# A change to a kernel

A Trainium2 kernel in raw Bass for eight cores. Each change is traced through the code before it is run; then its result is given, and at the end why.

## The inputs

From the reference program:

~~~python
D_MODEL = 1024
BATCH = 8
SEQ = 2048
DEPTH = 2
SG_WIDTH = D_MODEL // 2
SG_CHUNK = 128
SG_GROUPS = 4
CV_WIDTH = D_MODEL // 2
CV_KERNEL = 31
HEAD_DIM = 64
N_Q_HEADS = D_MODEL // 2 // HEAD_DIM
N_KV_HEADS = N_Q_HEADS // 4
Q_WIDTH = N_Q_HEADS * HEAD_DIM
KV_WIDTH = N_KV_HEADS * HEAD_DIM
WINDOW = 128
ROPE_THETA = 10000.0
SC_WIDTH = D_MODEL // 2
SC_KERNEL = 3
N_BRANCH = 4
BRANCH_WIDTH = D_MODEL // 2
D_FF = -(-8 * D_MODEL // (3 * 256)) * 256
EPS = 1e-6
_PROJ_WIDTHS = (2 * SG_WIDTH, 2 * CV_WIDTH, Q_WIDTH, KV_WIDTH, KV_WIDTH, 3 * SC_WIDTH, N_BRANCH * D_MODEL)
PROJ_WIDTH = sum(_PROJ_WIDTHS)
PROJ_SPLITS = tuple(sum(_PROJ_WIDTHS[:i + 1]) for i in range(len(_PROJ_WIDTHS) - 1))
kernel_name = "hybrid_gated_four_mixer_block"
def setup_inputs(seed: int = 0) -> dict:
    key = jax.random.key(seed)
    ks = jax.random.split(key, 24)
    f32 = jnp.float32
    nrm = lambda k, shape, scale: jax.random.normal(k, shape, f32) * scale
    gain = lambda k, shape: 1.0 + 0.02 * jax.random.normal(k, shape, f32)
    return {
        "x": nrm(ks[0], (BATCH, SEQ, D_MODEL), 1.0),
        "norm_mix": gain(ks[1], (DEPTH, D_MODEL)),
        "w_in": nrm(ks[2], (DEPTH, D_MODEL, PROJ_WIDTH), D_MODEL ** -0.5),
        "sg_ln_g": gain(ks[3], (DEPTH, SG_WIDTH)),
        "sg_ln_b": nrm(ks[4], (DEPTH, SG_WIDTH), 0.02),
        "sg_w": nrm(ks[5], (DEPTH, SG_GROUPS, SG_CHUNK, SG_CHUNK), SG_CHUNK ** -0.5),
        "sg_b": 1.0 + nrm(ks[6], (DEPTH, SG_GROUPS, SG_CHUNK), 0.1),
        "cv_w": nrm(ks[7], (DEPTH, CV_KERNEL, CV_WIDTH), CV_KERNEL ** -0.5),
        "cv_b": nrm(ks[8], (DEPTH, CV_WIDTH), 0.02),
        "cv_ln_g": gain(ks[9], (DEPTH, CV_WIDTH)),
        "cv_ln_b": nrm(ks[10], (DEPTH, CV_WIDTH), 0.02),
        "attn_sinks": nrm(ks[11], (DEPTH, N_Q_HEADS), 1.0),
        "sc_w": nrm(ks[12], (DEPTH, SC_KERNEL, SC_WIDTH), SC_KERNEL ** -0.5),
        "w_branch": nrm(ks[13], (DEPTH, N_BRANCH, BRANCH_WIDTH, D_MODEL), BRANCH_WIDTH ** -0.5),
        "w_out": nrm(ks[14], (DEPTH, D_MODEL, D_MODEL), 0.5 * D_MODEL ** -0.5),
        "norm_ffn": gain(ks[15], (DEPTH, D_MODEL)),
        "w_gate_up": nrm(ks[16], (DEPTH, D_MODEL, 2 * D_FF), D_MODEL ** -0.5),
        "w_down": nrm(ks[17], (DEPTH, D_FF, D_MODEL), D_FF ** -0.5),
        "norm_final": gain(ks[18], (D_MODEL,)),
    }
~~~

## The kernel

This version passes the check below. Parts that the changes do not touch are left out, as marked.

~~~python
import contextlib
import itertools
import numpy as np
import concourse.bass as bass
import concourse.mybir as mybir
from concourse.bass_utils import run_bass_kernel_spmd
F32 = mybir.dt.float32
BF16 = mybir.dt.bfloat16
AF = mybir.ActivationFunctionType
ALU = mybir.AluOpType
AX = mybir.AxisListType
D = 1024
S = 2048
NB = 512
HT = 1024
# ... lines 16 to 20 left out
SM_NMIX, SM_NFFN, SM_SGG, SM_SGB, SM_CVB, SM_CVG, SM_CVLB, SM_SINK, SM_SCW, SM_CVW, SM_N = 0, 8, 16, 20, 24, 28, 32, 36, 44, 56, 180
C_ID, C_M01, C_NF, C_ROT, C_HOT, C_BAND, C_N = 0, 128, 256, 264, 392, 456, 648
# ... lines 23 to 77 left out
    small = np.zeros((len(layers), 128, SM_N), f)
# ... lines 79 to 140 left out
        self.at = {}
# ... lines 142 to 150 left out
        self.at[event] = self.count[name]
        return self.sem(event[0]), n
    def done(self, *event):
        return self.step(1, event)
    def landed(self, *event):
        return self.step(16, event)
    def ev(self, *event):
        return self.sem(event[0]), 1 if self.known is None else self.known[event]
# ... lines 159 to 164 left out
        self.place = {}
    def take(self, key, freed):
        i = self.used % self.n
        self.used += 1
        before = self.free[i]
        self.free[i] = freed
        self.place[key] = i
        return i, before
    def at(self, key):
        return 0 if self.known is None else self.known[key]
# ... lines 175 to 185 left out
    for H in range(NP):
# ... lines 187 to 240 left out
def _program(nc, known):
    st = contextlib.ExitStack()
    L = Ledger(nc, st, known and known[0])
    done, landed, ev = L.done, L.landed, L.ev
    def dram(name, shape, kind="ExternalInput"):
        return nc.dram_tensor(name, list(shape), F32, kind=kind).ap()
    x_d = dram("x", [D, S])
# ... lines 248 to 256 left out
    consts_d = dram("consts", [128, C_N])
# ... lines 258 to 266 left out
    def view(off, shape, dtype):
        size = int(np.prod(shape)) * (4 if dtype == F32 else 2)
        flat = sb[:, off // 4:(off + size + 3) // 4]
        return shaped(flat if dtype == F32 else flat.bitcast(dtype), shape)
    def bank(i, shape=(NB,), dtype=F32):
        flat = ps[:, i * 512:(i + 1) * 512]
        if dtype == BF16:
            flat = flat.bitcast(BF16)
        return shaped(flat[:, 0:int(np.prod(shape))], shape)
    top = [0]
    def room(nbytes):
        at = top[0]
# ... lines 279 to 281 left out
    identb = view(room(256), (128,), BF16)
    onesb = view(room(256), (128,), BF16)
# ... lines 284 to 287 left out
    m01b = view(room(256), (128,), BF16)
# ... lines 289 to 303 left out
    XNO = [room(16384) for _ in range(2)]
    XN = [view(o, (8, HT), BF16) for o in XNO]
    R1 = room(22 * 2048)
    gT = view(R1, (22, HT), BF16)
    yA = view(R1, (4, HT), BF16)
    yAt = view(R1 + 8192, (4, HT), BF16)
    yD = view(R1 + 16384, (4, HT), BF16)
    MG = R1 + 24576
    mergedT = view(MG, (8, HT), BF16)
    ROPE = [[view(o + i * 4096, (HT,), F32) for i in range(2)] for o in (XCUR, R1 + 8192)]
    PU = [view(MG + r * 1536, (2, 2, 192), BF16) for r in range(4)]
    PT = [view(MG + 6144 + r * 1536, (6, 128), BF16) for r in range(4)]
    VP = [view(MG + 12288 + r * 2304, (9, 128), BF16) for r in range(2)]
    diag = [view((MG, XNO[1])[i // 2] + i % 2 * 7936, (31, 128), BF16) for i in range(4)]
# ... lines 318 to 324 stand in the diff
    xs = view(XS0, (8, NB), F32)
    xs0 = view(R1, (8, NB), F32)
    xs1 = [view(o, (4, NB), F32) for o in (R1, R1 + 16384)]
# ... lines 328 to 333 left out
    rs = [view(room(2048), (NB,), F32) for _ in range(2)]
    HB = [view(room(1024), (NB,), BF16) for _ in range(5)]
# ... lines 336 to 338 left out
    banks = Ring(8, places and places["banks"])
    fa = Ring(4, places and places["fa"])
    fd = Ring(4, places and places["fd"])
    hb = Ring(5, places and places["hb"])
    qt = Ring(2, places and places["qt"])
    rings = {"banks": banks, "fa": fa, "fd": fd, "hb": hb, "qt": qt}
    plan = _weight_plan()
    def weight(H, name):
        return W[plan[(H, name)][0]]
# ... lines 348 to 351 left out
    def sm_of(H):
        return smalls[lay(H)]
    def first(H):
# ... lines 355 to 363 stand in the diff
    def att_shape(H, t, e):
        if lone(H, t):
            return ((64, 128), (128, 64))[e]
        return 192, 0
    FIN = ((6, 7), (4, 5), (0, 1), (2, 3))
    AHEAD = (2, 0, 0, -4)
    def pe_program():
        pe = nc.tensor
        def take(key, freed):
            i, before = banks.take(key, freed)
            if before is not None:
                pe.wait_ge(*ev(*before))
            return i
        def dense(out, w, width, lo, rhs, nk=8):
            for k in range(nk):
                ins = pe.matmul(out, lhsT=w[:, k * width + lo:k * width + lo + 128], rhs=rhs(k), start=k == 0, stop=k == nk - 1)
            return ins
        def xr(H, b):
            return lambda k: XN[H % 2][:, k, cols(b)]
        def norm1(H, b):
            p = take(("n1", H, b), ("n1_ln", H, b))
            pe.wait_ge(*ev("n1_a", H, b))
# ... lines 386 to 395 stand in the diff
            g = take(("glu_g", H, c, b), ("glu_s", H, c, b))
            for k in range(8):
                if ready is not None:
                    pe.wait_ge(*ev("n1_x", H, ready, k))
                ins = pe.matmul(bank(g), lhsT=w[:, o + k * 256 + 128:o + k * 256 + 256], rhs=XN[H % 2][:, k, cols(b)], start=k == 0, stop=k == 7)
            ins.then_inc(*done("glu_g", H, c, b))
            a = take(("glu_a", H, c, b), ("glu_y", H, c, b))
            dense(bank(a), w[:, o:o + 2048], 256, 0, xr(H, b)).then_inc(*done("glu_a", H, c, b))
        def conv(c, b, k0, k1):
            if k0 == 0:
                pe.wait_ge(*ev("glu_y", 0, c, b))
# ... lines 407 to 409 left out
            for k in range(k0, k1):
                ins = pe.matmul(p, lhsT=diag[c][:, k, :], rhs=yglu[:, c, b * NB + k:b * NB + k + NB], start=k == 0, stop=k == 30)
            if k1 == 31:
                ins.then_inc(*done("cv_mm", c, b))
# ... lines 414 to 423 left out
        def short(H, c, b):
            w = weight(H, "sc%d" % c)
            if b == 0:
                pe.wait_ge(*w_ev(H, "sc%d" % c))
            p = take(("sc_c", H, c, b), ("sc_cg", H, c, b))
            dense(bank(p), w, 384, 0, xr(H, b)).then_inc(*done("sc_c", H, c, b))
            p = take(("sc_h", H, c, b), ("sc_pr", H, c, b))
            dense(bank(p), w, 384, 128, xr(H, b)).then_inc(*done("sc_h", H, c, b))
            p = take(("sc_b", H, c, b), ("sc_y", H, c, b))
            dense(bank(p), w, 384, 256, xr(H, b)).then_inc(*done("sc_b", H, c, b))
# ... lines 434 to 442 left out
        def values(H, b):
            w = weight(H, "kv")
            p = bank(take(("v", H, b), ("v_cp", H, b)), (4, 128))
            for ti in range(4):
                o = b * NB + ti * 128
                for k in range(8):
                    ins = pe.matmul(p[:, ti, :], lhsT=XN[H % 2][:, k, o:o + 128], rhs=w[:, k * 256 + 128:k * 256 + 256], start=k == 0, stop=k == 7)
# ... lines 450 to 464 left out
        def gate_v(H, ti):
            w = weight(H, "gv")
            if ti == 0:
                pe.wait_ge(*w_ev(H, "gv"))
            p = bank(take(("gv", H, ti), ("gv_g", H, ti)))
            for k in range(8):
                ins = pe.matmul(p, lhsT=XN[H % 2][:, k, ti * 128:(ti + 1) * 128], rhs=w[:, k * 512:(k + 1) * 512], start=k == 0, stop=k == 7)
            ins.then_inc(*done("gv_mm", H, ti))
        def mix(H, g, b):
            p = bank(take(("mix", H, g, b), ("mix_t", H, g, b)), (4, 128))
            if g == 0:
                pe.wait_ge(*ev("gv_v", H, b * 4 + 3))
            for i in range(4):
                ins = pe.matmul(p[:, i, :], lhsT=vhat[:, b * 4 + i, g * 128:(g + 1) * 128], rhs=wtril[:, g, :], start=True, stop=True)
            ins.then_inc(*done("mix_mm", H, g, b))
        def scores(H, t):
# ... lines 481 to 483 left out
            for e in range(2):
# ... lines 485 to 490 left out
                for q in range(2):
                    ins = pe.matmul(p[:, q, :], lhsT=qa[hh][:, q, i, :, :].rearrange("p g t -> p (g t)"), rhs=kv, start=True, stop=True)
                ins.then_inc(*done("att_s", H, t, e))
        def turns(H, t):
# ... lines 495 to 497 left out
            for s in range(1 if lone(H, t) else 0, 3):
                for q in range(2):
                    ins = pe.transpose(out=p[:, 2 * s + q, :], in_=pu[:, q, s * 128:(s + 1) * 128], identity=identb)
            ins.then_inc(*done("att_t", H, t))
        def weighted(H, t):
# ... lines 503 to 507 left out
            for e in range(2):
# ... lines 509 to 512 left out
                for i, (v, s) in enumerate(terms):
                    for q in range(2):
                        o = p[q * 64:(q + 1) * 64, e, :, :].rearrange("p g t -> p (g t)")
                        ins = pe.matmul(o, lhsT=v, rhs=pt[:, 2 * s + q, :], start=i == 0, stop=i == len(terms) - 1)
            ins.then_inc(*done("att_o", H, t))
        def attend(H, s):
            if 0 <= s - 2 < 16:
                weighted(H, s - 2)
            if 0 <= s - 1 < 16:
                turns(H, s - 1)
            if s < 16:
                scores(H, s)
# ... lines 525 to 565 left out
        def up(H, f, b, ready=False):
# ... lines 567 to 571 left out
            for k in range(8):
                if ready:
                    pe.wait_ge(*ev("n2_x", H, b, k))
                ins = pe.matmul(bank(g), lhsT=w[:, k * 512 + o:k * 512 + o + 128], rhs=XN[H % 2][:, k, cols(b)], start=k == 0, stop=k == 7)
# ... lines 576 to 586 left out
        def channel_norm(H, b):
# ... lines 588 to 592 left out
            dense(bank(p), onesb, 0, 0, lambda c: yC[:, c, cols(b)], 4).then_inc(*done("cl_1", H, b))
            p = take(("cl_2", H, b), ("cl_var", H, b))
            pe.wait_ge(*ev("cl_a", H, b))
            pe.matmul(bank(p), lhsT=onesb, rhs=SA[b], start=True, stop=False)
            pe.wait_ge(*ev("cl_sq", H, b, 3))
            pe.matmul(bank(p), lhsT=onesb, rhs=HB[hb.at(("cl", H, b, 3))], start=False, stop=True).then_inc(*done("cl_2", H, b))
        def norm_out(H, i, n):
            p = bank(take(("ny", H, i), ("ny_ln", H, i)), (n,))
            pe.wait_ge(*ev("yp_a" if H == 2 else "ny_a", H, i))
            pe.matmul(p, lhsT=onesb, rhs=SA[i % 2][:, 0:n], start=True, stop=False)
            pe.wait_ge(*ev("ny_sq", H, i, 7))
            pe.matmul(p, lhsT=onesb, rhs=HB[hb.at(("ny", H, i, 7))][:, 0:n], start=False, stop=True).then_inc(*done("ny_mm", H, i))
        def begin():
            pe.wait_ge(*ev("ones"))
# ... lines 607 to 615 stand in the diff
                if i < 2:
                    for k in range(4 * i, 4 * i + 4):
                        norm1_part(1, k)
# ... lines 619 to 629 left out
        def mixers(H):
# ... lines 631 to 646 left out
            for i in range(12):
                if 0 <= i + AHEAD[H] < 8:
                    gate_u(H, i + AHEAD[H])
                if i < 8:
# ... lines 651 to 675 stand in the diff
                        merge(H, j, b, ni)
                    attend(H, 2 * j + b + 1)
        def tail(H):
            last_gate(H, 0, 0)
            last_gate(H, 0, 1)
            attend(H, 17)
# ... lines 682 to 747 left out
        for H in range(NP):
# ... lines 749 to 754 left out
    def act_program():
        ac = nc.scalar
# ... lines 757 to 761 left out
        def fresh(key, freed):
            i, before = fa.take(key, freed)
# ... lines 764 to 766 left out
        def fresh_half(key, freed):
            i, before = hb.take(key, freed)
            if before is not None:
                ac.wait_ge(*ev(*before))
            return HB[i]
        def inverse_root(name, H, i, r, p, scale):
            tables(LOGEXP)
            ac.activation(out=r, in_=p, func=AF.Ln, bias=epst, scale=scale).then_inc(*done(name + "_ln", H, i))
# ... lines 775 to 793 stand in the diff
            s = fresh_half(("n2", H, b, k), freed)
            ac.activation(out=s, in_=xcur[:, k, cols(b)], func=AF.Square).then_inc(*done("n2_sq", H, b, k))
        def n2_root(H, b):
            ac.wait_ge(*ev("n2_mm", H, b))
            inverse_root("n2", H, b, rs[b], bank(banks.at(("n2", H, b))), 1.0 / D)
        def glu(H, c, b):
            tables(EXPS, GELUS, SILUS)
            ac.wait_ge(*ev("glu_g", H, c, b))
            s = fresh(("glu", H, c, b), ("glu_y", H, c, b))
            ac.activation(out=s, in_=bank(banks.at(("glu_g", H, c, b))), func=AF.Tanh, scale=0.5).then_inc(*done("glu_s", H, c, b))
        def conv_out(c, b):
            ac.wait_ge(*ev("cv_mm", c, b))
            ac.activation(out=yC[:, c, cols(b)], in_=bank(banks.at(("cv", c, b))), func=AF.Identity,
                          bias=smalls[0][:, SM_CVB + c:SM_CVB + c + 1], scale=0.5).then_inc(*done("cv_y", c, b))
        def conv_done(H, c):
# ... lines 809 to 822 stand in the diff
            ac.copy(out=s, in_=bank(banks.at(("k", H, b)))).then_inc(*done("k_b", H, b))
        def query(H, i):
            ac.wait_ge(*ev("q_mm", H, i))
            s = fresh_half(("q", H, i), ("q_rot", H, i))
            ac.copy(out=s, in_=bank(banks.at(("q", H, i)))).then_inc(*done("q_b", H, i))
# ... lines 828 to 844 left out
        def gate_v(H, ti):
            tables(GELUS)
            ac.wait_ge(*ev("gv_mm", H, ti))
            s = fresh(("gv", H, ti), ("gv_v", H, ti))
            ac.activation(out=s, in_=bank(banks.at(("gv", H, ti))), func=AF.Gelu).then_inc(*done("gv_g", H, ti))
# ... lines 850 to 868 left out
        def soft(H, t, e):
            tables(EXPS, LOGEXP)
            a = ast[:, t % 6, :]
            nk, lo = att_shape(H, t, e)
# ... lines 873 to 877 left out
            for q in range(2):
                g = e * 2 + q
                ins = ac.activation(out=PU[t % 4][:, q, e, lo:lo + nk], in_=p[:, q, :], func=AF.Exp, bias=a[:, 4 + g:5 + g], scale=0.125,
# ... lines 881 to 904 left out
        def up(H, f, b):
# ... lines 906 to 908 left out
            ac.activation(out=s, in_=bank(banks.at(("up_g", H, f, b))), func=AF.Silu).then_inc(*done("up_s", H, f, b))
        def ny_square(H, i, j):
            if H == 2:
                n, c0, at = NB, i * NB, i * NB
                freed = ("yp_d", H, i, max(j, 1)) if j < 6 else (("yp_a", H, i) if j == 6 else ("ny_mm", H, i))
            else:
                n, c0 = 256, i * 256
                at = c0 if i == 3 and j >= 4 else i // 2 * NB
# ... lines 917 to 919 left out
            ac.activation(out=s, in_=xcur[:, j, c0:c0 + n], func=AF.Square).then_inc(*done("ny_sq", H, i, j))
        def ny_root(H, i):
            n = NB if H == 2 else 256
            r = rs[i] if H == 2 else rs[i // 2][:, i % 2 * 256:i % 2 * 256 + 256]
# ... lines 924 to 936 stand in the diff
            for k in range(8):
                n1_square(0, 1, k)
            n1_root(0, 1)
# ... lines 940 to 957 left out
            channel_square(0, 1, 1)
            for c in (2, 3):
# ... lines 960 to 969 stand in the diff
                key(H, 1)
                channel_out(H, 1)
# ... lines 972 to 981 left out
            for i in range(12):
                if 0 <= i + AHEAD[H] < 8:
# ... lines 984 to 1004 stand in the diff
                    attended(H, u - 1)
                turned(H, u)
# ... lines 1007 to 1113 left out
        for H in range(NP):
# ... lines 1115 to 1120 left out
    def dve_program():
        ve = nc.vector
        tap = [None]
        def fresh(key, freed):
            i, before = fd.take(key, freed)
# ... lines 1126 to 1128 left out
        def stt(out, in0, scalar, in1, op0, op1):
            return ve.scalar_tensor_tensor(out=out, in0=in0, scalar=scalar, in1=in1, op0=op0, op1=op1)
        def tt(out, in0, in1, op):
            return ve.tensor_tensor(out=out, in0=in0, in1=in1, op=op)
        def setup():
# ... lines 1134 to 1148 stand in the diff
        def diagonal(c):
            if c == 0:
                ve.wait_ge(*ev("const", 0))
            idb = identb.rearrange("p (o t) -> p o t", o=1).to_broadcast([128, 31, 128])
            cw = smalls[0][:, SM_CVW + c * 31:SM_CVW + (c + 1) * 31].rearrange("p (k o) -> p k o", o=1).to_broadcast([128, 31, 128])
            tt(diag[c], idb, cw, ALU.mult).then_inc(*done("diag", c))
        def n1_add(H, b, k):
            s = HB[hb.at(("n1", H, b, k))]
            ve.wait_ge(*ev("n1_sq", H, b, k))
            if k == 1:
                tt(rs[b], HB[hb.at(("n1", H, b, 0))], s, ALU.add).then_inc(*done("n1_d", H, b, 1))
            elif k < 6:
                ve.wait_ge(*ev("n1_d", H, b, k - 1))
                tt(rs[b], rs[b], s, ALU.add).then_inc(*done("n1_d", H, b, k))
            else:
                ve.wait_ge(*ev("n1_d", H, b, k - 1))
                tt(SA[b], rs[b], s, ALU.add).then_inc(*done("n1_a", H, b))
# ... lines 1166 to 1172 stand in the diff
            ve.wait_ge(*ev("n2_sq", H, b, k))
            if k == 1:
                tt(rs[b], HB[hb.at(("n2", H, b, 0))], s, ALU.add).then_inc(*done("n2_d", H, b, 1))
            elif k < 6:
                ve.wait_ge(*ev("n2_d", H, b, k - 1))
                tt(rs[b], rs[b], s, ALU.add).then_inc(*done("n2_d", H, b, k))
            else:
                ve.wait_ge(*ev("n2_d", H, b, k - 1))
                tt(SA[b], rs[b], s, ALU.add).then_inc(*done("n2_a", H, b))
        def n2_scale(H, b, k):
            if k == 0:
                ve.wait_ge(*ev("n2_rs", H, b))
# ... lines 1185 to 1191 stand in the diff
                ve.wait_ge(*ev("hist", H))
                ve.tensor_copy(out=yglu[:, :, 0:30], in_=yhist).then_inc(*done("glu_e", H))
        def glu(H, c, b):
            ve.wait_ge(*ev("glu_s", H, c, b))
            ve.wait_ge(*ev("glu_a", H, c, b))
            stt(yglu[:, c, 30 + b * NB:30 + (b + 1) * NB], FA[fa.at(("glu", H, c, b))], 1.0, bank(banks.at(("glu_a", H, c, b))),
                ALU.add, ALU.mult).then_inc(*done("glu_y", H, c, b))
        def conv_tap(H, c, k):
            w = sm_of(H)[:, SM_CVW + c * 31 + k:SM_CVW + c * 31 + k + 1]
            if k == 0:
                ve.wait_ge(*ev("glu_y", H, c, 1))
                if c >= 2:
                    ve.wait_ge(*ev("conv_y", H, c - 2))
                ins = ve.tensor_scalar(out=cacc[c % 2], in0=yglu[:, c, 0:HT], scalar1=w, scalar2=None, op0=ALU.mult)
            else:
                ve.wait_ge(*ev("tap", H, c, k - 1))
                ins = stt(cacc[c % 2], yglu[:, c, k:k + HT], w, cacc[c % 2], ALU.mult, ALU.add)
            ins.then_inc(*done("tap", H, c, k))
# ... lines 1210 to 1243 left out
        def short_edge(H, c, b):
            if c == 0 and H == 3:
                ve.wait_ge(*ev("yp_a", 2, b))
            if c:
                ve.wait_ge(*ev("sc_y", H, c - 1, b))
            if first(H) and b == 0:
                ve.memset(pr[0][:, 0:2], 0.0).then_inc(*done("sc_e", H, c, b))
            else:
                ve.wait_ge(*(ev("sc_k", H, c, 0) if b else ev("sc_k", H - 1, c, 1)))
                ve.tensor_copy(out=pr[b][:, 0:2], in_=phist[:, c, :]).then_inc(*done("sc_e", H, c, b))
        def short_mul(H, c, b):
            ve.wait_ge(*ev("sc_h", H, c, b))
            ve.wait_ge(*ev("sc_cg", H, c, b))
            tt(pr[b][:, 2:2 + NB], bank(banks.at(("sc_h", H, c, b))), FA[fa.at(("sc_cg", H, c, b))], ALU.mult).then_inc(*done("sc_pr", H, c, b))
        def short_keep(H, c, b):
            ve.wait_ge(*ev("sc_pr", H, c, b))
            ve.tensor_copy(out=phist[:, c, :], in_=pr[b][:, NB:NB + 2]).then_inc(*done("sc_k", H, c, b))
        def short_taps(H, c, b):
            ac = FA[fa.at(("sc_ac", H, c, b))]
            w = SM_SCW + c * 3
            ve.wait_ge(*ev("sc_ac", H, c, b))
            stt(ac, pr[b][:, 1:1 + NB], sm_of(H)[:, w + 1:w + 2], ac, ALU.mult, ALU.add).then_inc(*done("sc_t", H, c, b))
            ve.wait_ge(*ev("sc_t", H, c, b))
            stt(ac, pr[b][:, 0:NB], sm_of(H)[:, w:w + 1], ac, ALU.mult, ALU.add).then_inc(*done("sc_u", H, c, b))
        def short_out(H, c, b):
            ve.wait_ge(*ev("sc_b", H, c, b))
            ve.wait_ge(*ev("sc_u", H, c, b))
            tt(yD[:, c, cols(b)], FA[fa.at(("sc_ac", H, c, b))], bank(banks.at(("sc_b", H, c, b))), ALU.mult).then_inc(*done("sc_y", H, c, b))
        def short(H, c, b):
            short_edge(H, c, b)
            short_mul(H, c, b)
            short_keep(H, c, b)
            short_taps(H, c, b)
            short_out(H, c, b)
# ... lines 1278 to 1300 left out
        def query_c(H, i):
            ve.wait_ge(*ev("q_rot", H, i))
            c = fresh(("q_c", H, i), ("q_t", H, i))
            tt(c, bank(banks.at(("qr", H, i))), ROPE[min(H, 1)][1][:, cols(i // 4)], ALU.mult).then_inc(*done("q_c", H, i))
# ... lines 1305 to 1314 left out
        def gate_stats(H, ti):
            vg = FA[fa.at(("gv", H, ti))]
            ve.wait_ge(*ev("gv_g", H, ti))
            ve.bn_stats(out=gst[:, ti, 0:6], in_=vg).then_inc(*done("gv_s", H, ti))
            ve.wait_ge(*ev("gv_s", H, ti))
            ve.bn_aggr(out=gst[:, ti, 6:8], in_=gst[:, ti, 0:6]).then_inc(*done("gv_m", H, ti))
            ve.wait_ge(*ev("gv_m", H, ti))
            ve.tensor_scalar(out=gst[:, ti, 8:9], in0=gst[:, ti, 7:8], scalar1=EPS, scalar2=None, op0=ALU.add).then_inc(*done("gv_e", H, ti))
        def gate_scale(H, ti):
            if ti == 0 and H:
                for j in (4, 5):
                    ve.wait_ge(*ev("xst%d" % j, H - 1, 1))
            ve.wait_ge(*ev("gv_p", H, ti))
            ve.tensor_scalar(out=vhat[:, ti, :], in0=FA[fa.at(("gv", H, ti))], scalar1=gst[:, ti, 6:7], scalar2=gst[:, ti, 9:10],
# ... lines 1329 to 1334 stand in the diff
            ve.wait_ge(*ev("sgb", l))
            ve.wait_ge(*ev("t1_mm", l))
            p = bank(banks.at(("t1", l)), (4, 128))
            for g in range(4):
                ins = stt(T1[:, g, :], p[:, g, :], smalls[l][:, SM_SGB + g:SM_SGB + g + 1], T1[:, g, :], ALU.mult, ALU.add)
            ins.then_inc(*done("t1", l))
        def mix(H, g, b):
            if g == 0 and b == 0:
                ve.wait_ge(*ev("t1", H // 2))
            ve.wait_ge(*ev("mix_mm", H, g, b))
            gt = fresh(("mix", H, g, b), ("mix_y", H, g, b)).rearrange("p (a b) -> p a b", a=4)
            stt(gt, bank(banks.at(("mix", H, g, b)), (4, 128)), sm_of(H)[:, SM_SGG + g:SM_SGG + g + 1],
                T1[:, g:g + 1, :].to_broadcast([128, 4, 128]), ALU.mult, ALU.add).then_inc(*done("mix_t", H, g, b))
        def soft_max(H, t):
            a = ast[:, t % 6, :]
            hh = t % 2
            if t == 0 and H == 2:
                ve.wait_ge(*ev("const", 1))
            for e in range(2):
                nk, _ = att_shape(H, t, e)
                ve.wait_ge(*ev("att_s", H, t, e))
                ins = ve.tensor_reduce(out=a[:, 2 * e:2 * e + 2], in_=bank(banks.at(("att_s", H, t, e)), (2, nk)), axis=AX.X, op=ALU.max)
# ... lines 1357 to 1361 left out
        def soft_scale(H, t):
# ... lines 1363 to 1372 left out
            for g in range(4):
                nk, lo = att_shape(H, t, g // 2)
                p = pu[:, g % 2, g // 2, lo:lo + nk]
                ins = ve.tensor_scalar(out=p, in0=p, scalar1=a[:, 24 + g:25 + g], scalar2=None, op0=ALU.mult)
# ... lines 1377 to 1399 left out
        def down(H, j, c0, n=NB):
# ... lines 1401 to 1428 left out
        def ny_add(i, j):
# ... lines 1430 to 1433 left out
            if j == 1:
                tt(acc, HB[hb.at(("ny", H, i, 0))][:, 0:256], s, ALU.add).then_inc(*done("ny_d", H, i, 1))
# ... lines 1436 to 1443 left out
        def final_pair(b, js):
            for j in js:
                final(2, b, b * NB, NB, j)
        def begin():
            setup()
# ... lines 1449 to 1458 stand in the diff
            diagonal(3)
            glu(0, 0, 1)
            glu(0, 1, 1)
# ... lines 1462 to 1474 left out
        def mixers(H):
# ... lines 1476 to 1497 left out
            if H == 3:
                final_pair(0, FIN[0])
            key_c(H, 1)
            if H == 3:
                final_pair(1, FIN[0])
# ... lines 1503 to 1506 left out
            key_put(H, 1)
            for i in range(1, 8):
                query_a(H, i)
# ... lines 1510 to 1563 stand in the diff
                    final_pair(u - 1, FIN[3])
                merge(H, j, b, 1)
                merge(H, j, b, 2)
# ... lines 1567 to 1725 left out
        for H in range(NP):
# ... lines 1727 to 1732 left out
    def pool_program():
        po = nc.gpsimd
# ... lines 1735 to 1758 left out
        def load(H, name):
            slot, old = plan[(H, name)]
            src = weight_src(H, name)
            if old is not None:
                po.wait_ge(*ev(*_finished(*old)))
# ... lines 1764 to 1773 stand in the diff
        def load_mask(l):
            if l:
                po.wait_ge(*ev("mix_mm", 2 * l - 1, 3, 1))
            po.dma_start(out=wtril.rearrange("p g t -> p (g t)"), in_=sgw_d[l]).then_inc(*landed("sgw", l))
        def clear_values(H):
            if H:
                po.wait_ge(*ev("dn_mm", H - 1, 7, NB))
            else:
                po.wait_ge(*ev("cv_mm", 1, 1))
            for r in range(2):
                ins = po.memset(VP[r], 0.0)
            ins.then_inc(*done("vp_0", H))
        def old_values(H):
            po.wait_ge(*ev("vp_0", H))
            po.tensor_copy(out=V[:, 0, :], in_=V[:, 8, :]).then_inc(*done("v_old", H))
        def tt(out, in0, in1, op):
            return po.tensor_tensor(out=out, in0=in0, in1=in1, op=op)
        def key_sum(H, b):
            po.wait_ge(*ev("k_c", H, b))
# ... lines 1793 to 1796 left out
        def query_sum(H, j):
            po.wait_ge(*ev("q_c", H, j))
            i, before = qt.take(("q", H, j), ("q_put", H, j, 1))
            if before is not None:
                po.wait_ge(*ev(*before))
            tt(QT[i], FD[fd.at(("q_a", H, j))], FD[fd.at(("q_c", H, j))], ALU.add).then_inc(*done("q_t", H, j))
        def gate_root(H, ti):
            po.wait_ge(*ev("gv_e", H, ti))
            tt(gst[:, ti, 9:10], gst[:, ti, 8:9], mhalf, ALU.pow).then_inc(*done("gv_p", H, ti))
        def mix(H, g, b):
            if g == 0 and b == 0:
                po.wait_ge(*ev("u_y", H, 7))
            po.wait_ge(*ev("mix_t", H, g, b))
            tt(yA[:, g, cols(b)], FD[fd.at(("mix", H, g, b))], uT[:, g, cols(b)], ALU.mult).then_inc(*done("mix_y", H, g, b))
# ... lines 1811 to 1854 left out
        def mixers(H):
            if H:
# ... lines 1857 to 1863 left out
                load(H, "sc1")
            else:
                load(H, "sc1")
            key_sum(H, 0)
            key_sum(H, 1)
            load(H, "gv")
            for i in range(6):
# ... lines 1871 to 1892 stand in the diff
                    merge(H, j, b, 1)
                    if b == 1:
                        load(H, ("g2", "g3", "g4", "g5", "g6", "g7", "gc0", "gc1")[j])
# ... lines 1896 to 1898 left out
                if j % 2:
                    load(H, ("b2", "b3", "bc", "o0")[j // 2])
# ... lines 1901 to 1939 left out
        for H in range(NP):
# ... lines 1941 to 1944 left out
            else:
                for j in range(4, 8):
                    load(H, "d%d" % j)
    def sp_program():
        sp = nc.sync
# ... lines 1950 to 1961 stand in the diff
            load_ropes(0)
        def load_offsets(l):
            if l:
                sp.wait_ge(*ev("mix_t", 2 * l - 1, 3, 1))
            sp.dma_start(out=T1.rearrange("p g t -> p (g t)"), in_=sgb_d[l]).then_inc(*landed("sgb", l))
        def load_ropes(H):
            if H:
                sp.wait_ge(*ev("dn_mm", H - 1, 7, NB))
            t0 = H % 2 * HT
            for i in range(2):
                sp.dma_start(out=ROPE[min(H, 1)][i], in_=rope_d[i][:, t0:t0 + HT]).then_inc(*landed("rope", H, i))
        def load_norm(H, b):
            if b == 0:
                sp.wait_ge(*ev("att_s", H - 1, 15, 1))
                if H >= 2:
                    for j in range(8):
                        sp.wait_ge(*ev("xst%d" % j, H - 2, 1))
            else:
                sp.wait_ge(*ev("mg_b", H - 1, 7, 1, 2))
            t0 = H % 2 * HT + b * NB
            src = x_src(H)[:, t0:t0 + NB].rearrange("(kc p) t -> p kc t", p=128)
# ... lines 1983 to 1987 left out
        def load_x(H, j, b):
            sp.wait_ge(*ev("ml_x", H, j, b))
            t0 = H % 2 * HT
            c0, n = (0, HT) if j < 4 else (b * NB, NB)
            sp.dma_start(out=xcur[:, j, c0:c0 + n], in_=x_src(H)[j * 128:(j + 1) * 128, t0 + c0:t0 + c0 + n]).then_inc(
                *landed("xd%d" % j if b and j >= 4 else "xc%d" % j, H))
        def store_x(H, j):
            sp.wait_ge(*ev("dn_x", H, j, NB))
            t0 = H % 2 * HT
            sp.dma_start(out=xm_d[j * 128:(j + 1) * 128, t0:t0 + HT], in_=xcur[:, j, :]).then_inc(*landed("xst%d" % j, H, 1))
        def store_y(H, i, c0, n, j):
# ... lines 1999 to 2003 left out
            else:
                sp.dma_start(out=out, in_=xcur[:, j, c0:c0 + n]).then_inc(*landed("y", H, i, j))
        load_first()
        for H in range(NP):
# ... lines 2008 to 2019 left out
                for j in range(4, 8):
                    load_x(H, j, b)
# ... lines 2022 to 2031 stand in the diff
        for j in range(8):
            sp.wait_ge(*ev("xst%d" % j, 2, 1))
        sp.wait_ge(*ev("y", 3, 3, 7))
# ... lines 2035 to 2040 left out
    return L.at, {name: ring.place for name, ring in rings.items()}
# ... lines 2042 to 2061 left out
~~~

## The check

Each version is built for the chip and then run in the instruction-level simulator with its race detector on. The run must end, and the outputs must be finite and agree with the reference within bounds. A version can fail by a data race, a semaphore race, a deadlock, NaN or inf, wrong values, a read of memory that it has not written, or a refusal by the build. The simulator fills memory that was never written with NaN and refuses most reads of bytes that still belong to an earlier tile.

## Change 1, to the kernel above

~~~diff
--- before.py
+++ after.py
@@ -318,7 +318,7 @@
     V = view(room(2304), (9, 128), BF16)
     YC = room(8192)
     yC = view(YC, (4, HT), BF16)
-    cst = view(YC, (C_N,), F32)
+    cst = view(R1 + 16384, (C_N,), F32)
     XS0 = room(8448)
     yglu = view(XS0, (4, 30 + HT), BF16)
     cacc = [view(room(4096), (HT,), F32) for _ in range(2)]
@@ -355,9 +355,14 @@
         return H % 2 == 0
     def cols(b):
         return slice(b * NB, (b + 1) * NB)
-    def x_in(H, b, k):
+    def piece(H, i):
+        if H or i == 1:
+            return i, 0, NB
+        return 0, i // 2 * 256, 256
+    def x_in(H, i, k):
+        b, c0, n = piece(H, i)
         if b == 0:
-            return xs[:, k, :]
+            return xs[:, k, c0:c0 + n]
         return xs0[:, k, :] if H == 0 else xs1[k // 4][:, k % 4, :]
     def lone(H, t):
         return first(H) and t < 2
@@ -386,10 +391,26 @@
             pe.matmul(bank(p), lhsT=onesb, rhs=SA[b], start=True, stop=False)
             pe.wait_ge(*ev("n1_sq", H, b, 7))
             pe.matmul(bank(p), lhsT=onesb, rhs=HB[hb.at(("n1", H, b, 7))], start=False, stop=True).then_inc(*done("n1_mm", H, b))
-        def norm1_part(b, k):
-            p = take(("n1", 0, b), ("n1_ln", 0, b)) if k == 0 else banks.place[("n1", 0, b)]
-            pe.wait_ge(*ev("n1_sq", 0, b, k))
-            pe.matmul(bank(p), lhsT=onesb, rhs=HB[hb.at(("n1", 0, b, k))], start=k == 0, stop=k == 7).then_inc(*done("n1_s", b, k))
+        def norm1_part(i, k):
+            n = piece(0, i)[2]
+            p = take(("n1", 0, i), ("n1_ln", 0, i)) if k == 0 else banks.place[("n1", 0, i)]
+            pe.wait_ge(*ev("n1_sq", 0, i, k))
+            pe.matmul(bank(p, (n,)), lhsT=onesb, rhs=HB[hb.at(("n1", 0, i, k))][:, 0:n], start=k == 0, stop=k == 7).then_inc(*done("n1_s", i, k))
+        def glu_half(c, h):
+            w = weight(0, "cf0")
+            o = c * 2048
+            n = slice(h * 256, h * 256 + 256)
+            if h == 0:
+                take(("glu_g", 0, c, 0), ("glu_s", 0, c, 0))
+                take(("glu_a", 0, c, 0), ("glu_y", 0, c, 0))
+            for name, lo in (("glu_g", 128), ("glu_a", 0)):
+                p = bank(banks.place[(name, 0, c, 0)])
+                for k in range(8):
+                    if c == 0 and lo:
+                        pe.wait_ge(*ev("n1_x", 0, 2 * h, k))
+                    ins = pe.matmul(p[:, n], lhsT=w[:, o + k * 256 + lo:o + k * 256 + lo + 128], rhs=XN[0][:, k, n], start=k == 0, stop=k == 7)
+                if h:
+                    ins.then_inc(*done(name, 0, c, 0))
         def glu(H, c, b, ready=None):
             w = weight(H, "cf%d" % (c // 2))
             o = c % 2 * 2048
@@ -607,9 +628,13 @@
             for k in range(8):
                 norm1_part(0, k)
             pe.wait_ge(*ev("w0a"))
-            glu(0, 0, 0, 0)
+            glu_half(0, 0)
+            for k in range(8):
+                norm1_part(2, k)
+            glu_half(0, 1)
             pe.wait_ge(*w_ev(0, "cf0"))
-            glu(0, 1, 0)
+            glu_half(1, 0)
+            glu_half(1, 1)
             for i, k0 in enumerate(range(0, 31, 8)):
                 conv(0, 0, k0, min(k0 + 8, 31))
                 conv(1, 0, k0, min(k0 + 8, 31))
@@ -651,25 +676,25 @@
                     query(H, i)
                 if 0 < i < 8:
                     query_turn(H, i - 1)
+                if i == 3:
+                    short(H, 1, 0)
+                if i == 6:
+                    short(H, 1, 1)
             gate_v(H, 0)
             query_turn(H, 7)
-            for ti in range(1, 4):
+            for ti in range(1, 8):
                 gate_v(H, ti)
-            short(H, 1, 0)
-            for ti in range(4, 8):
-                gate_v(H, ti)
-            short(H, 1, 1)
+                if ti > 4:
+                    mix(H, ti - 5, 0)
             short(H, 2, 0)
-            for g in range(2):
-                for b in range(2):
-                    mix(H, g, b)
+            mix(H, 3, 0)
+            mix(H, 0, 1)
             short(H, 2, 1)
-            for g in range(2, 4):
-                for b in range(2):
-                    mix(H, g, b)
+            for g in range(1, 4):
+                mix(H, g, 1)
             short(H, 3, 0)
+            attend(H, 0)
             short(H, 3, 1)
-            attend(H, 0)
             for j in range(8):
                 for b in range(2):
                     for ni in range(3):
@@ -775,19 +800,21 @@
             ac.wait_ge(*ev(name + "_ln", H, i))
             ac.activation(out=r, in_=r, func=AF.Exp, scale=-0.5).then_inc(*done(name + "_rs", H, i))
         def n1_square(H, b, k):
+            n = piece(H, b)[2]
             if H == 0:
                 freed = ("n1_s", b, k)
                 if k % 2 == 0:
-                    ac.wait_ge(*ev("xb%d" % k if b else "xa%d" % k))
+                    ac.wait_ge(*ev("x%d" % k, b))
             else:
                 freed = ("n1_d", H, b, max(k, 1)) if k < 6 else (("n1_a", H, b) if k == 6 else ("n1_mm", H, b))
                 if k == 0 or b and k == 4:
                     ac.wait_ge(*ev(("xt", "xu")[k // 4] if b else "xs", H))
             s = fresh_half(("n1", H, b, k), freed)
-            ac.activation(out=s, in_=x_in(H, b, k), func=AF.Square).then_inc(*done("n1_sq", H, b, k))
+            ac.activation(out=s[:, 0:n], in_=x_in(H, b, k), func=AF.Square).then_inc(*done("n1_sq", H, b, k))
         def n1_root(H, b):
             ac.wait_ge(*(ev("n1_mm", H, b) if H else ev("n1_s", b, 7)))
-            inverse_root("n1", H, b, rs[b], bank(banks.at(("n1", H, b))), 1.0 / D)
+            o, c0, n = piece(H, b)
+            inverse_root("n1", H, b, rs[o][:, c0:c0 + n], bank(banks.at(("n1", H, b)), (n,)), 1.0 / D)
         def n2_square(H, b, k):
             freed = ("n2_d", H, b, max(k, 1)) if k < 6 else (("n2_a", H, b) if k == 6 else ("n2_mm", H, b))
             ac.wait_ge(*ev("wo_x", H, k, b))
@@ -809,14 +836,18 @@
             ac.wait_ge(*ev("tap", H, c, 30))
             ac.activation(out=yC[:, c, :], in_=cacc[c % 2], func=AF.Identity,
                           bias=sm_of(H)[:, SM_CVB + c:SM_CVB + c + 1], scale=0.5).then_inc(*done("conv_y", H, c))
-        def short(H, c, b):
+        def short_copy(H, c, b):
             ac.wait_ge(*ev("sc_c", H, c, b))
             cg = fresh(("sc_cg", H, c, b), ("sc_pr", H, c, b))
             ac.copy(out=cg, in_=bank(banks.at(("sc_c", H, c, b)))).then_inc(*done("sc_cg", H, c, b))
+        def short_tap(H, c, b):
             ac.wait_ge(*ev("sc_pr", H, c, b))
             a = fresh(("sc_ac", H, c, b), ("sc_y", H, c, b))
             ac.activation(out=a, in_=pr[b][:, 2:2 + NB], func=AF.Identity,
                           scale=sm_of(H)[:, SM_SCW + c * 3 + 2:SM_SCW + c * 3 + 3]).then_inc(*done("sc_ac", H, c, b))
+        def short(H, c, b):
+            short_copy(H, c, b)
+            short_tap(H, c, b)
         def key(H, b):
             ac.wait_ge(*ev("k_mm", H, b))
             s = fresh_half(("k", H, b), ("k_rot", H, b))
@@ -924,13 +955,16 @@
             ac.wait_ge(*ev("ny_mm", H, i))
             inverse_root("ny", H, i, r, bank(banks.at(("ny", H, i)), (n,)), 1.0 / D)
         def begin():
+            ac.dma_start(out=cst[:, 0:128], in_=consts_d[:, 0:128]).then_inc(*landed("ident"))
             ac.dma_start(out=smalls[0], in_=small_d[0]).then_inc(*landed("small", 0))
-            ac.dma_start(out=cst, in_=consts_d).then_inc(*landed("cst"))
             tables(LOGEXP)
             ac.wait_ge(*ev("ones"))
             for k in range(8):
                 n1_square(0, 0, k)
             n1_root(0, 0)
+            for k in range(8):
+                n1_square(0, 2, k)
+            n1_root(0, 2)
             glu(0, 0, 0)
             glu(0, 1, 0)
             tables(LOGEXP)
@@ -960,10 +994,12 @@
                 conv_out(c, 1)
                 channel_square(0, 1, c)
         def mixers(H):
-            short(H, 0, 0)
+            short_copy(H, 0, 0)
             if H == 0:
                 channel_mean(H, 1)
-            short(H, 0, 1)
+            short_copy(H, 0, 1)
+            short_tap(H, 0, 0)
+            short_tap(H, 0, 1)
             key(H, 0)
             if H == 0:
                 channel_root(H, 1)
@@ -984,21 +1020,25 @@
                     gate_u(H, i + AHEAD[H])
                 if i < 8:
                     query(H, i)
-            for ti in range(4):
+                if i == 3:
+                    short(H, 1, 0)
+                if i == 6:
+                    short(H, 1, 1)
+            for ti in range(8):
                 gate_v(H, ti)
-            short(H, 1, 0)
-            for ti in range(4, 8):
-                gate_v(H, ti)
-            short(H, 1, 1)
             short(H, 2, 0)
             short(H, 2, 1)
             short(H, 3, 0)
+            soft(H, 0, 0)
+            soft(H, 0, 1)
             short(H, 3, 1)
             for u in range(16):
                 j, b = divmod(u, 2)
-                soft(H, u, 0)
+                if u:
+                    soft(H, u, 0)
                 merge(H, j, b, 0)
-                soft(H, u, 1)
+                if u:
+                    soft(H, u, 1)
                 merge(H, j, b, 1)
                 merge(H, j, b, 2)
                 if u:
@@ -1134,15 +1174,17 @@
             ve.memset(mhalf, -0.5)
             ve.memset(epst, EPS)
             ve.memset(onesb, 1.0).then_inc(*done("ones"))
+            ve.wait_ge(*ev("ident"))
+            ve.tensor_copy(out=identb, in_=cst[:, C_ID:C_ID + 128])
+            ve.wait_ge(*ev("small", 0))
+            sinks(0)
+        def constants():
             ve.wait_ge(*ev("cst"))
-            ve.tensor_copy(out=identb, in_=cst[:, C_ID:C_ID + 128])
             ve.tensor_copy(out=rotb, in_=cst[:, C_ROT:C_ROT + 128])
             ve.tensor_copy(out=hotb, in_=cst[:, C_HOT:C_HOT + 64])
             ve.tensor_copy(out=bandb, in_=cst[:, C_BAND:C_BAND + 192])
             ve.tensor_copy(out=nfin, in_=cst[:, C_NF:C_NF + 8])
-            ve.tensor_copy(out=m01b, in_=cst[:, C_M01:C_M01 + 128])
-            ve.wait_ge(*ev("small", 0))
-            sinks(0)
+            ve.tensor_copy(out=m01b, in_=cst[:, C_M01:C_M01 + 128]).then_inc(*done("const", 2))
         def sinks(l):
             ve.tensor_scalar(out=nsinks[l], in0=smalls[l][:, SM_SINK:SM_SINK + 8], scalar1=-1.0, scalar2=None, op0=ALU.mult).then_inc(
                 *done("const", l))
@@ -1166,7 +1208,8 @@
         def n1_scale(H, b, k):
             if k == 0:
                 ve.wait_ge(*ev("n1_rs", H, b))
-            stt(XN[H % 2][:, k, cols(b)], x_in(H, b, k), sm_of(H)[:, SM_NMIX + k:SM_NMIX + k + 1], rs[b],
+            o, c0, n = piece(H, b)
+            stt(XN[H % 2][:, k, o * NB + c0:o * NB + c0 + n], x_in(H, b, k), sm_of(H)[:, SM_NMIX + k:SM_NMIX + k + 1], rs[o][:, c0:c0 + n],
                 ALU.mult, ALU.mult).then_inc(*done("n1_x", H, b, k))
         def n2_add(H, b, k):
             s = HB[hb.at(("n2", H, b, k))]
@@ -1185,7 +1228,7 @@
             stt(XN[H % 2][:, k, cols(b)], xcur[:, k, cols(b)], sm_of(H)[:, SM_NFFN + k:SM_NFFN + k + 1], rs[b],
                 ALU.mult, ALU.mult).then_inc(*done("n2_x", H, b, k))
         def glu_edge(H):
-            ve.wait_ge(*ev("n1_x", H, 0 if H == 0 else 1, 7))
+            ve.wait_ge(*ev("n1_x", H, 2 if H == 0 else 1, 7))
             if first(H):
                 ve.memset(yglu[:, :, 0:30], 0.0).then_inc(*done("glu_e", H))
             else:
@@ -1329,6 +1372,7 @@
                              op0=ALU.subtract, op1=ALU.mult).then_inc(*done("gv_v", H, ti))
         def mask(l):
             mk = m01b.rearrange("p (o t) -> p o t", o=1).to_broadcast([128, 4, 128])
+            ve.wait_ge(*ev("const", 2))
             ve.wait_ge(*ev("sgw", l))
             tt(wtril, wtril, mk, ALU.mult).then_inc(*done("wtril", l))
         def offsets(l):
@@ -1449,10 +1493,13 @@
             diagonal(0)
             for k in range(8):
                 n1_scale(0, 0, k)
+            diagonal(1)
+            for k in range(8):
+                n1_scale(0, 2, k)
             glu_edge(0)
-            diagonal(1)
             glu(0, 0, 0)
             glu(0, 1, 0)
+            constants()
             diagonal(2)
             for k in range(8):
                 n1_scale(0, 1, k)
@@ -1510,54 +1557,38 @@
                 if i > 1:
                     query_put(H, i - 2)
                 query_c(H, i - 1)
-                if H == 3 and i in (2, 3, 5, 6):
-                    final_pair((i + 1) % 3, FIN[(i + 1) // 3])
+                if H == 3 and i in (2, 3, 6, 7):
+                    final_pair(i % 2, FIN[1 + i // 6])
+                if i == 4:
+                    short(H, 1, 0)
+                if i == 7:
+                    short(H, 1, 1)
             query_put(H, 6)
+            query_c(H, 7)
             gate_stats(H, 0)
-            query_c(H, 7)
             gate_stats(H, 1)
             gate_scale(H, 0)
             query_put(H, 7)
-            gate_stats(H, 2)
-            gate_scale(H, 1)
-            gate_stats(H, 3)
-            gate_scale(H, 2)
-            short_edge(H, 1, 0)
-            short_mul(H, 1, 0)
-            gate_scale(H, 3)
-            short_keep(H, 1, 0)
-            short_taps(H, 1, 0)
-            short_out(H, 1, 0)
-            short_edge(H, 1, 1)
-            gate_stats(H, 4)
-            gate_stats(H, 5)
-            gate_scale(H, 4)
-            gate_stats(H, 6)
-            gate_scale(H, 5)
-            gate_stats(H, 7)
-            gate_scale(H, 6)
-            short_mul(H, 1, 1)
+            for ti in range(2, 8):
+                gate_stats(H, ti)
+                gate_scale(H, ti - 1)
+                if ti > 5:
+                    mix(H, ti - 6, 0)
             gate_scale(H, 7)
-            short_keep(H, 1, 1)
-            short_taps(H, 1, 1)
-            short_out(H, 1, 1)
-            short_edge(H, 2, 0)
-            short_mul(H, 2, 0)
-            short_keep(H, 2, 0)
-            short_taps(H, 2, 0)
-            for g in range(2):
-                for b in range(2):
-                    mix(H, g, b)
-            short_out(H, 2, 0)
+            mix(H, 2, 0)
+            short(H, 2, 0)
+            mix(H, 3, 0)
+            mix(H, 0, 1)
             short(H, 2, 1)
-            for g in range(2, 4):
-                for b in range(2):
-                    mix(H, g, b)
+            for g in range(1, 4):
+                mix(H, g, 1)
             short(H, 3, 0)
+            soft_max(H, 0)
             short(H, 3, 1)
             for u in range(16):
                 j, b = divmod(u, 2)
-                soft_max(H, u)
+                if u:
+                    soft_max(H, u)
                 merge(H, j, b, 0)
                 soft_scale(H, u)
                 if H == 3 and 0 < u < 3:
@@ -1764,10 +1795,11 @@
             po.dma_start(out=W[slot][:, 0:src.shape[1]], in_=src).then_inc(*landed("w%d" % slot, H, name))
         def load_first():
             src = weight_src(0, "cf0")
+            po.wait_ge(*ev("x0", 0))
             po.dma_start(out=W[0][:, 0:2048], in_=src[:, 0:2048]).then_inc(*landed("w0a"))
-            po.wait_ge(*ev("xa4"))
+            po.wait_ge(*ev("w0a"))
             po.dma_start(out=W[0][:, 2048:4096], in_=src[:, 2048:4096]).then_inc(*landed("w0", 0, "cf0"))
-            po.wait_ge(*ev("xb2"))
+            po.wait_ge(*ev("x2", 1))
             load(0, "cf1")
             load(0, "sc0")
             load(0, "kv")
@@ -1871,22 +1903,19 @@
                 query_sum(H, i)
             load(H, "sc2")
             query_sum(H, 6)
+            load(H, "g0")
+            query_sum(H, 7)
             load(H, "sc3")
             gate_root(H, 0)
-            query_sum(H, 7)
-            for ti in range(1, 6):
-                gate_root(H, ti)
-            for ti in range(6, 8):
+            for ti in range(1, 8):
                 gate_root(H, ti)
             load(H, "b0")
-            load(H, "g0")
-            for g in range(2):
-                for b in range(2):
-                    mix(H, g, b)
+            for g in range(4):
+                mix(H, g, 0)
+            mix(H, 0, 1)
             load(H, "g1")
-            for g in range(2, 4):
-                for b in range(2):
-                    mix(H, g, b)
+            for g in range(1, 4):
+                mix(H, g, 1)
             load(H, "b1")
             for j in range(8):
                 for b in range(2):
@@ -1950,12 +1979,15 @@
         def x_src(H):
             return x_d if lay(H) == 0 else xm_d
         def load_first():
-            for b in range(2):
-                if b:
-                    sp.wait_ge(*ev("w0a"))
+            for i in (0, 2, 1):
+                b, c0, n = piece(0, i)
                 for k in range(0, 8, 2):
-                    src = x_d[k * 128:(k + 2) * 128, cols(b)].rearrange("(kc p) t -> p kc t", p=128)
-                    sp.dma_start(out=(xs, xs0)[b][:, k:k + 2, :], in_=src).then_inc(*landed("xb%d" % k if b else "xa%d" % k))
+                    if i:
+                        sp.wait_ge(*ev("x%d" % k, 0 if i == 2 else 2))
+                for k in range(0, 8, 2):
+                    src = x_d[k * 128:(k + 2) * 128, b * NB + c0:b * NB + c0 + n].rearrange("(kc p) t -> p kc t", p=128)
+                    sp.dma_start(out=(xs, xs0)[b][:, k:k + 2, c0:c0 + n], in_=src).then_inc(*landed("x%d" % k, i))
+            sp.dma_start(out=cst[:, 128:C_N], in_=consts_d[:, 128:C_N]).then_inc(*landed("cst"))
             load_offsets(0)
             sp.dma_start(out=smalls[1], in_=small_d[1]).then_inc(*landed("small1", 1))
             sp.wait_ge(*ev("w2", 0, "cf1"))
@@ -2022,10 +2054,12 @@
             if H == 1:
                 load_offsets(1)
             if H < 2:
-                for j in range(8):
+                for j in range(7):
                     store_x(H, j)
             if H + 1 < NP:
                 load_ropes(H + 1)
+            if H < 2:
+                store_x(H, 7)
         for i in range(4):
             for j in range(8):
                 store_y(3, i, i * 256, 256, j)
~~~

### Trace

1. Hunks in order.
 - `cst` moves from `YC` to `R1 + 16384`.
 - `piece`/`x_in` split the first column block of H=0 into pieces 0 and 2 of 256 columns.
 - PE: `norm1_part` takes a width, `glu_half` is new, `begin` is reordered.
 - PE mixers: `short(H, 1, *)` enters the query loop, `mix` enters the gate loop, and `attend(H, 0)` goes before `short(H, 3, 1)`.
 - ACT: narrowed squares and roots, `short` split in two, an "ident" DMA, the same reorders.
 - DVE: `constants()`, event `("const", 2)`, `glu_edge` waits on piece 2, the same reorders, a new `final_pair` schedule.
 - Pool: `load_first` waits, `g0` earlier, a new mix order.
 - SP: three x pieces, the rest of `cst`, `store_x(H, 7)` after `load_ropes`.

2. `cst` bytes. 648 × 4 = 2592, so it covers R1+16384..18976. `xs0` is 8 × 512 × 4 = 16384 bytes at R1 and ends where `cst` begins. `diag[0]` starts at MG = R1+24576 and `diag[1]` 7936 bytes behind it. `yD` and `xs1[1]` do overlap `cst`. Could `yD` be written before `cst` is read? `yD` is written by DVE in `short_out`, far behind `constants()`, which waits for `ev("cst")`, and between the two `mask(0)` waits on `("const", 2)`, which the last copy of `constants()` raises. `xs1` belongs to H of 1 or more. No clash.

3. Who writes the constants before they are read? Columns 0:128 come by the "ident" DMA and DVE waits for it before `identb`. Columns 128:648 come by "cst". `rotb`, `hotb`, `bandb` and `m01b` are now written after `glu(0, 1, 0)`. DVE issues `diagonal(2)` after `constants()`, and conv for channel 2 multiplies by `diag[2]`, before the mixers where PE turns keys and queries. The conv wait line is left out, but it must cover `diag`. `mask` adds a wait on `("const", 2)`, raised by DVE itself earlier in its queue. The counts of "const" run 1 for sinks(0), then 2 for `constants()`, all from DVE.

4. Semaphore sharing on "x0", "x2", "x4", "x6". Each gets three DMAs: 16 for piece 0, 32 for piece 2, 48 for piece 1. The Trainium skill on DMA warns that two DMAs in flight on one semaphore can fill a count early. Here SP runs `sp.wait_ge(*ev("x%d" % k, 0 if i == 2 else 2))` for all four k before issuing the next round. When 16 is awaited, only piece 0 can have added to it. Pool waits "x0" ≥ 16 and "x2" ≥ 48, both reachable with no Pool work. This closes.

5. Pieces by hand. `piece(0,0)` = (0,0,256), `piece(0,2)` = (0,256,256), `piece(0,1)` = (1,0,512), `piece(1,0)` = (0,0,512). The Ln and Exp go to `rs[0][:, 0:256]`, then `rs[0][:, 256:512]`. `n1_scale` writes `XN[0]` columns 0:256, 256:512 and 512:1024. Squares fill `s[:, 0:n]` and the matmul reads `[:, 0:n]`, so no unwritten half is read. H of 1 or more keeps the full width.

6. `yglu` lies over `xs`. `glu_edge` waits for `n1_x` of (0, 2, 7); ACT's reads of `xs` precede `n1_rs` of piece 2, which precedes that scale. The 30-column memset therefore cannot hit live x.

7. PSUM of `glu_half`. Banks in order: n1 piece 0 → 0, glu_g → 1, glu_a → 2, n1 piece 2 → 3, then 4 and 5, conv 6 and 7, n1 piece 1 → 0 after `n1_ln`. Does the second half's `start=True` spoil the first? The Trainium skill on PSUM states that `first_mm` clears written bits over the bank but not data, and the first half's group is already complete at k=7. The increment is attached only at h=1, and matmuls complete in program order, so readers see both halves.

8. Start-up cycle? ACT square (2,5) needs the slot freed by `n1_s` of (2,0), which PE raises after `glu_half(0, 0)`. That needs `w0a` and `n1_x` of piece 0; `n1_root(0, 0)` precedes the piece 2 squares on ACT. DVE scales piece 0 before waiting for piece 2. No cycle.

9. `short(H, 1, 0)` in the query loop: PE and ACT at i=3, DVE at i=4. PE takes for H=0, numbered from gu3=0: q1, qr0, gu4, q2, qr1, gu5, q3=7, qr2=8, sc_c=9, sc_h=10, sc_b=11, gu6=12, q4=13, qr3=14. sc_h needs `q_c` of 0, q4 needs `q_c` of 1, qr3 needs gu5's bank. Those come from earlier trips. ACT raises `sc_cg`, then blocks on `sc_pr` until DVE passes `query_a(4)` and `query_c(3)`. `query_c(3)` needs only ACT's `query(3)`. Does `query_a(4)` need ACT's `query(4)`, which stands behind the block? Its lines are left out; a wait there on `q_b` would close a cycle. The printed lines show none, so this remains open.

10. `short_copy` pair. ACT now waits for `sc_c` of (0,1) before `sc_ac` of (0,0). Six short banks plus two channel-norm banks are eight, so PE does not need `sc_y` of (0,0) for a bank. `fa` holds four tiles, enough for two copies and two taps. The DVE and PE lines around the H=0 channel norm are left out.

11. Gate and mix. PE order is (0,0), (1,0), (2,0), (3,0), (0,1), (1,1), (2,1), (3,1); DVE and Pool match. PE `mix(0, 0)` after `gate_v(5)` waits `gv_v` of 3; b=1 waits `gv_v` of 7. The fifth DVE mix needs a `mix_y` from Pool, whose `gate_root`s have finished by then. `load_mask` and `load_offsets` wait on (3,1), still last.

12. Pool `g0` before `query_sum(7)`. Slot safety follows `_finished(*old)` in `load`, with one semaphore per slot. The plan is left out; `sc1` finishing earlier is consistent with the move.

13. Early attention and `final_pair`. PE, ACT and DVE all place unit 0 between `short(3,0)` and `short(3,1)`, and `if u:` skips the repeat. For H=3, i=2,3 give b=0,1 with FIN[1] and i=6,7 give b=0,1 with FIN[2]; each pair occurs once.

14. SP tail. `load_ropes(H+1)` waits `dn_mm` of (H,7); `store_x(H, 7)` follows, and nothing that raises `dn_mm` needs that store. Order and bytes hold.

15. Weighing. No printed line gives a fault. The main doubt is the hang of step 9 resting on an unseen wait, with a lesser one in step 10. The riskiest new access is `cst` over `yD`, closed by DVE's waits on "ident", "cst" and `("const", 2)` ahead of every `short_out`. The forecast is a pass, with deadlock the likeliest alternative.

Verdict before the run: it passes the check (chance of passing: 66 in 100).

### Result

The version deadlocked.

~~~text
DeadlockException: Deadlock detected!
simulate(): machine quiescent with 5 timeline(s) still parked — deadlock:
  Core 0: ACT waits for DVE, DVE waits for ACT.
  Core 0: ACT is stuck at I-14557 (EventSemaphore, just before kernel.py:846): s_sc_pr (Sem130) is 2 and must be >= 3. DVE I-18104 (TensorTensor, kernel.py:1172) would add 1, but comes 13 instructions after I-18091, where DVE is stuck; 29 more instructions would add to it.
  Core 0: DVE is stuck at I-18091 (EventSemaphore, just before kernel.py:1172): s_q_b (Sem140) is 4 and must be >= 5. ACT I-14564 (TensorCopy, kernel.py:858) would add 1, but comes 7 instructions after I-14557, where ACT is stuck; 27 more instructions would add to it.
  Core 0: PL is stuck at I-23716 (EventSemaphore, just before kernel.py:1822): s_q_c (Sem144) is 3 and must be >= 4. DVE I-18099 (TensorTensor, kernel.py:1172) would add 1, but comes 8 instructions after I-18091, where DVE is stuck; 28 more instructions would add to it.
  Core 0: PE is stuck at I-902 (EventSemaphore, just before kernel.py:485): s_q_b (Sem140) is 4 and must be >= 5. ACT I-14564 (TensorCopy, kernel.py:858) would add 1, but comes 7 instructions after I-14557, where ACT is stuck; 27 more instructions would add to it.
  Core 0: SP is stuck at I-24870 (EventSemaphore, just before kernel.py:2016): s_att_s (Sem151) is 0 and must be >= 32. PE I-1159 (Matmult, kernel.py:513) would add 1, but comes 257 instructions after I-902, where PE is stuck; 127 more instructions would add to it.
~~~

## Trying a fix

Step 9 left this open: ACT's `short(H, 1, 0)` wants `s_sc_pr` at 3, while DVE's `query_a(4)` wants `s_q_b` at 5, raised by ACT's later `query(4)`. `i == 6` against DVE's 7 repeats it. ACT must run `query(4)` and `query(7)` before those shorts.

~~~diff
--- before.py
+++ after.py
@@ -1021,7 +1021,7 @@
                 if i < 8:
                     query(H, i)
-                if i == 3:
+                if i == 4:
                     short(H, 1, 0)
-                if i == 6:
+                if i == 7:
                     short(H, 1, 1)
             for ti in range(8):
~~~

ACT now raises `q_b` for queries 4 and 7 before it waits for `sc_pr`, matching DVE's trips. PE may keep its earlier trips: `q4` and `q7` take banks freed without the new shorts' `sc_pr`, for every `AHEAD`. Ring sizes and byte ranges stay. A fault hidden behind this hang, in left-out load slots, `final` waits or the early attention, remains the main risk. Chance of passing: 74 in 100.

The patched version passed the check.

The run confirms that issuing `query(4)` and `query(7)` ahead of ACT's shorts removes the cycle, and bears out the cause's reading of `query_a(4)`, whose lines are left out and which the cause stated outright. The patch cures the fault. It gives up one trip of earliness for ACT's `short_copy` as well as its `short_tap`; PE and DVE keep their trips. The patched version was not run on a chip.

## Why change 1 failed

The rule is from the code and the message: each engine takes its stream in order, so when two engines each wait for an instruction that stands behind the other's wait, neither can pass. Before the change, ACT ran this `short` after all eight queries, so nothing that a DVE query trip needed stood behind a wait on `sc_pr` of that block.

A chip would likely hang too (not run): the Trainium skill's page on hangs names unsatisfiable semaphore waits as a cause.

The trace in hindsight. Step 9 found the right pair and then let it go. It asked "Does `query_a(4)` need ACT's `query(4)`, which stands behind the block?" and closed with "The printed lines show none, so this remains open"; step 15 then forecast a pass.

The lines of `query_a` are left out, but the printed lines around it make a yes likely. `query_sum` adds the `q_a` and `q_c` tiles, and `query_c` multiplies the bank `qr` by `ROPE[min(H, 1)][1]`. So `query_a` most likely supplies the unrotated term of its query. The printed sources are ACT's `HB` copy, which exists only after `q_b`, and the PSUM bank `q`. ACT's `query` reads that bank with no printed wait on a DVE read of it, so a DVE read would have to wait for ACT's copy; the Trainium skill's page on PSUM says that two engines reading one bank and quadrant at once collide. Either source points to a wait on `q_b`. Step 15's "No printed line gives a fault" passed over the same evidence.

The doubt left in step 10 did no harm: the patched version keeps those lines and passes.

To carry over. When a block that needs a reply from another engine moves into a loop, compare the trip at which each engine issues its half. Check whether the replying engine must first consume something that the waiting engine issues only after its wait.
